# A change to a kernel

A Trainium2 kernel in raw Bass. Each change is traced through the code before it is run; then its result is given, and at the end why.

## The inputs

From the reference program:

~~~python
D_MODEL = 1024
BATCH = 1
SEQ = 256
DEPTH = 2
N_MIXERS = 4
N_PER_MIXER = tuple((DEPTH - m + N_MIXERS - 1) // N_MIXERS for m in range(N_MIXERS))
PLE_DIM = 256
ROPE_THETA = 10000.0
EPS = 1e-6
Q_BLOCK = 128
D_FF = (-((-8 * D_MODEL) // 3) + 255) // 256 * 256
GLA_HEADS = 4
GLA_DK = D_MODEL // 2
GLA_DV = D_MODEL
GLA_HK = GLA_DK // GLA_HEADS
GLA_HV = GLA_DV // GLA_HEADS
GLA_RANK = 16
GLA_TAU = 16.0
GLA_CHUNK = 64
GLA_IN = 2 * GLA_DK + 2 * GLA_DV + 2 * GLA_RANK
DIFF_HEAD_DIM = 64
DIFF_HEADS = D_MODEL // (2 * DIFF_HEAD_DIM)
DIFF_IN = 3 * D_MODEL
SSD_D_INNER = 2 * D_MODEL
SSD_HEAD_DIM = 64
SSD_HEADS = SSD_D_INNER // SSD_HEAD_DIM
SSD_GROUPS = 8
SSD_STATE = 128
SSD_CONV = 5
SSD_CHUNK = 128
SSD_CONV_DIM = SSD_D_INNER + 2 * SSD_GROUPS * SSD_STATE
SSD_IN = SSD_D_INNER + SSD_CONV_DIM + 2 * SSD_HEADS
DIL_PAIRS = ((128, 1), (512, 4), (2048, 16))
DIL_GROUPS = len(DIL_PAIRS)
DIL_HEADS = 16
DIL_HEAD_DIM = 64
DIL_WIDTH = DIL_HEADS * DIL_HEAD_DIM
def setup_inputs(seed=0):
    out = dict(first_inputs(seed))
    for name, value in second_inputs(seed + 1).items():
        if name != "x":
            out[name + "_2"] = value
    return out
def setup_inputs(seed=0):
    import zlib
    import numpy as np
    out = dict(_drawn_inputs(seed))
    spreads = {}
    factors = {'ple_norm': 4.369,
     'gla_b_gate_f': 8.0,
     'gla_b_gate_b': 8.0,
     'diff_lam_q1': 4.683,
     'diff_lam_k1': 6.922,
     'diff_lam_q2': 3.745,
     'diff_lam_k2': 6.36,
     'norm_g_2': 4.069,
     'q_norm_g_2': 8.0,
     'k_norm_g_2': 8.0}
    for name, (base, spread) in spreads.items():
        noise = np.random.default_rng([zlib.crc32(name.encode()), seed]).standard_normal(out[name].shape)
        drawn = base * np.exp(spread * noise) if base else spread * noise
        out[name] = jnp.asarray(drawn.astype(out[name].dtype))
    for name, factor in factors.items():
        out[name] = (out[name] * factor).astype(out[name].dtype)
    return out
~~~

## The kernel

This version passes the check below. Parts that the changes do not touch are left out, as marked.

~~~python
import math
from contextlib import ExitStack
import numpy as np
import concourse.bass as bass
from concourse import mybir
from concourse.alu_op_type import AluOpType as ALU
F32 = mybir.dt.float32
F32R = mybir.dt.float32r
U32 = mybir.dt.uint32
ACT = mybir.ActivationFunctionType
AXX = mybir.AxisListType.X
P = 128
SEQ, D = 256, 1024
TT = SEQ // P
KT = D // P
NW = 512
# ... lines 17 to 25 left out
GLA_H, GLA_HK, GLA_HV, GLA_C, GLA_R = 4, 128, 256, 64, 16
GLA_K = GLA_H * GLA_HK
GLA_TAU = 16.0
# ... lines 29 to 48 left out
TILES += [IN] * 8 + OUT
MB_OUT = MB_IN + 8
END = [0]
for _n in TILES:
    END.append(END[-1] + _n)
UNITS = END[-1]
Z_COLS = 2 * GLA_R * KT
PACE, SLOTS, RING = 4, 12, 8
Z_AT = 4
WARM, KEEP = 4, 2
AHEAD = 6
PAIRED = (FFN_IN0, FFN_IN1, CV_IN, MB_IN)
LAST = ((0, 0, NW), (1, 0, NW // 2), (1, NW // 2, NW))
PIECES = ("gla0 q0", "gla0 q1", "gla1 q0", "gla1 q1", "mix0 h1", "mix0 q0", "mix0 q1", "ple0 q1", "gate0 t0", "gate0 t1", "df q1", "mix1 h1", "mix1 q0", "mix1 q1", "ple1 q1", "gate1 t0", "gate1 t1",
          "cv q0", "cv q1", "mb h1", "mb q0", "mb q1")
GATE_ORDER = ((0, 0), (0, 1), (1, 0), (0, 2), (0, 3))
PAIR_ORDER = ((0, 0), (0, 1), (1, 0), (1, 1), (0, 2), (0, 3), (1, 2), (1, 3))
ORDERS = dict.fromkeys((FFN_IN0, FFN_IN1, MB_IN), ((0, 0), (1, 0), (0, 1), (1, 1), (0, 2), (0, 3), (1, 2), (1, 3)))
ORDERS[DF_IN] = ((0, 0), (0, 1), (0, 2), (1, 0), (0, 3), (1, 1), (1, 2), (1, 3))
def piece(name):
    return PIECES.index(name)
def slot(name):
    return int(name[-1])
def turn(name):
    return sum(slot(other) == slot(name) for other in PIECES[:piece(name) + 1])
def order_of(tile):
    return ORDERS[tile] if tile in ORDERS else PAIR_ORDER
def done_at(tile):
    return END[tile + 1] + (2 if tile in PAIRED else 1 if tile == DF_IN else 0)
def plan(first, tiles, steps, ends_first=False):
    base = END[first]
    found = [(base + u, 1, n, step, arg) for u, row in steps.items() for n, (step, arg) in enumerate(row)]
    found += [(END[first + t + 1], 0 if ends_first else 2, 0, "tile", t) for t in range(tiles)]
    return [(u, step, arg) for u, _, _, step, arg in sorted(found, key=lambda x: x[:3])]
GLA_ORDER = {
    "pe": (
        (4, "zT", 0), (5, "z4", 0), (7, "gates", 0), (16, "scores", 0),
# ... lines 86 to 97 stand in the diff
DF_ORDER = {
    "pe": (
        (1, "second", 0), (11, "qkT", 0), (11, "qkT", 1), (12, "qkT", 2), (13, "scores", 0), (13, "qkT", 3),
        (13, "scores", 1), (16, "scores", 2), (16, "aT", 0), (18, "qkT", 4), (18, "scores", 3), (18, "aT", 1),
        (19, "qkT", 5), (20, "qkT", 6), (20, "qkT", 7), (20, "scores", 4), (20, "aT", 2), (21, "scores", 5),
        (21, "av", 0), (21, "aT", 3), (21, "av", 1), (21, "scores", 6), (22, "scores", 7), (22, "aT", 4),
        (24, "pair", 0), (24, "av", 2), (24, "av", 3), (25, "aT", 5), (25, "av", 4), (25, "aT", 6), (25, "av", 5),
        (25, "aT", 7), (26, "pair", 1), (26, "av", 6), (26, "av", 7), (27, "pair", 2), (28, "pair", 3),),
    "act": (
        (5, "tile", 0), (8, "tile", 1), (11, "qkT", 0), (12, "qkT", 1), (12, "tile", 2), (12, "qkT", 2),
        (13, "qkT", 3), (14, "scores", 0), (15, "scores", 1), (16, "tile", 3), (16, "aT", 0), (16, "scores", 2),
        (18, "qkT", 4), (18, "aT", 1), (18, "scores", 3), (18, "qkT", 5), (19, "qkT", 6), (19, "qkT", 7),
        (20, "tile", 4), (20, "scores", 4), (20, "aT", 2), (20, "scores", 5), (20, "aT", 3), (21, "av", 1),
        (21, "scores", 6), (21, "aT", 4), (24, "scores", 7), (24, "pair", 0), (24, "tile", 5), (24, "av", 3),
        (24, "aT", 5), (25, "aT", 6), (26, "av", 5), (26, "aT", 7), (26, "pair", 1), (27, "av", 7), (28, "pair", 2),
        (28, "pair", 3),),
    "dve": (
        (5, "rope", 0), (6, "more", 0), (6, "sums", 0), (8, "rope", 1), (8, "sums", 1), (8, "more", 1),
        (9, "unit", 1), (11, "sums", 2), (11, "rope", 2), (11, "more", 2), (11, "scores", 0), (12, "scores", 1),
        (13, "soft", 0), (16, "unit", 2), (17, "scores", 2), (17, "soft", 1), (17, "rope", 3), (17, "scores", 3),
        (17, "sums", 3), (17, "more", 3), (18, "soft", 2), (19, "scores", 4), (19, "soft", 3), (19, "scores", 5),
        (19, "soft", 4), (21, "scores", 6), (22, "osums", 0), (22, "scores", 7), (22, "norm", 0), (22, "soft", 5),
        (22, "soft", 6), (23, "pair", 0), (23, "osums", 1), (23, "soft", 7), (24, "norm", 1), (25, "osums", 2),
        (25, "pair", 1), (26, "norm", 2), (27, "osums", 3), (27, "norm", 3), (27, "pair", 2), (28, "pair", 3),),
    "pool": (
        (4, "sums", 0), (8, "sums", 1), (12, "sums", 2), (16, "sums", 3), (21, "osums", 0), (24, "osums", 1),
        (26, "osums", 2), (28, "osums", 3),),
}
DF_SCORED_AT = {arg: u for u, step, arg in DF_ORDER["pe"] if step == "scores"}
DF_S_BANKS = [(4, 5) if _h % 2 == 0 else tuple(2 * ((DF_IN + DF_SCORED_AT[_h] // 4 + 1) % 2) + _m for _m in range(2))
              for _h in range(DF_H)]
MB_QK = (0, 1, 3, 4)
MB_PAIRS, MB_GROUPS = MB_H // 2, MB_H // 4
MB_S_BANKS = [(6, 7) if _i in (1, 2) else (4, 5) for _i in range(MB_PAIRS)]
MB_ORDER = {
    "pe": (
        (11, "qkT", 0), (12, "qkT", 1), (13, "scores", 0), (13, "scores", 1), (18, "scores", 2), (18, "scores", 3),
        (22, "qkT", 2), (22, "av", 0), (22, "pT", 4), (22, "av", 1), (24, "qkT", 3), (24, "pT", 5), (25, "av", 2), (25, "scores", 4), (27, "scores", 5),
        (28, "av", 3), (28, "scores", 6), (30, "pT", 10),
        (31, "zT", 0), (31, "zT", 1), (31, "pT", 11), (31, "av", 4), (31, "av", 5), (31, "pT", 12),
        (31, "scores", 7), (31, "pT", 13), (33, "av", 6), (33, "pT", 14), (34, "pT", 15), (34, "zT", 2),
        (34, "zT", 3), (34, "av", 7),),
    "act": (
        (3, "tile", 0), (6, "tile", 1), (8, "qkT", 0), (10, "qkT", 1), (12, "tile", 2), (13, "exp", 0),
        (14, "exp", 1), (15, "exp", 2), (16, "tile", 3), (16, "exp", 3), (16, "exp", 4), (18, "exp", 5),
        (20, "tile", 4), (20, "exp", 6), (20, "exp", 7), (22, "qkT", 2), (22, "pT", 4), (22, "oT", 0), (24, "tile", 5),
        (24, "qkT", 3), (24, "pT", 5), (25, "exp", 8), (26, "exp", 9), (27, "exp", 10), (28, "tile", 6),
# ... lines 145 to 147 left out
        (35, "zT", 3), (36, "yhi", 3),),
    "dve": (
        (3, "sums", 0), (8, "unit", 0), (8, "sums", 1), (8, "unit", 1), (12, "max", 0), (12, "max", 1),
        (13, "blk", 0), (13, "max", 2), (14, "blk", 1), (15, "blk", 2), (16, "sums", 2), (17, "max", 3),
        (17, "max", 4), (17, "max", 5), (17, "blk", 3), (18, "unit", 2), (18, "max", 6),
        (18, "max", 7), (19, "sums", 3), (20, "blk", 6), (21, "blk", 7), (22, "unit", 3), (25, "max", 8),
# ... lines 154 to 161 left out
T_BANKS = (4, 5, 6, 7)
# ... lines 163 to 170 left out
        self.sem, self.value = sem, {}
    def up(self, name, by=1):
# ... lines 173 to 177 left out
def build(nc, stream, x, p, cols_d, rows_d, consts_d, wgate_d, out):
    ctx = ExitStack()
    with ctx:
        def sb(name, shape, dt=F32, scope=ctx):
            return scope.enter_context(nc.sbuf_tensor(name, shape, dt))
        sems = {}
        def sem(name):
            if name not in sems:
                sems[name] = ctx.enter_context(nc.semaphore(name))
            return sems[name]
        bank = [ctx.enter_context(nc.psum_tensor(f"bank{b}", [P, NW], F32)) for b in range(8)]
# ... lines 189 to 195 left out
        Y = (sb("y_hi", [P, KT, SEQ], F32R), sb("y_lo", [P, KT, SEQ], F32R))
        PT = (sb("p_hi", [P, 2, SEQ], F32R), sb("p_lo", [P, 2, SEQ], F32R))
        p_tok = sb("p_tok", [P, 2, TT, PLE])
        cols = sb("cols", [P, N_COLS])
        consts = sb("consts", [P, N_CONST])
        rows = sb("rows", [P, N_ROWS])
        junk = sb("junk", [P, NW])
        stats = sb("stats", [P, 8, 2, TT])
        ms = sb("ms", [P, 8, 2, TT])
        rstd = sb("rstd", [P, 8, TT])
        neg_half = sb("neg_half", [P, 16])
        spare = sb("spare", [P, TT])
        sb("to_128_of_256", [P, 56])
        ident = consts[:, K_ID:K_ID + P]
        def phase():
            return ExitStack()
        s = phase()
        qk_tok = sb("gla_qk_tok", [P, 2, TT, GLA_K], scope=s)
        la = sb("gla_log_a", [P, TT, 2 * GLA_K], scope=s)
        qkT = sb("gla_qkT", [P, 2, GLA_H * SEQ], scope=s)
        qE = sb("gla_qE", [P, 2, GLA_H * SEQ], scope=s)
        kE = sb("gla_kE", [P, 2, GLA_H * SEQ], scope=s)
        gv = sb("gla_v", [P, TT, D], scope=s)
        gr = sb("gla_r", [P, TT, D], scope=s)
        gtmp = sb("gla_tmp", [P, 4, NW], scope=s)
        wg = sb("gla_wgate", [P, GLA_K], scope=s)
        warm, zR = gr[:, 0, 0:SEQ], gr[:, 0, SEQ:2 * SEQ]
        zT = gr[0:4 * GLA_R + 1, 0, 2 * SEQ:3 * SEQ]
        spread = gr[0:4 * GLA_R + 1, 0, 3 * SEQ:3 * SEQ + P]
        factor = gr[:, 1, 0:SEQ]
        wz = sb("gla_wz", [P, KT, 2, 2 * GLA_R], F32R, scope=s)
        decay = sb("gla_decay", [P, 2, GLA_H * 4], scope=s)
        oss = sb("gla_oss", [P, 3, TT * GLA_H], scope=s)
        s.close()
        kD = qk_tok[:, :, :, :].rearrange("p a t n -> p a (t n)")
        la4 = la[:, :, :].rearrange("p t (g n) -> p (t g) n", n=NW)
        edges = kD[:, 1, 0:NW + GLA_C]
# ... lines 233 to 239 stand in the diff
        mid = sb("ffn_mid", [P, 2, 2, TT, P], scope=s)
        blk = sb("ffn_blk", [P, 2, NW], scope=s)
        land = sb("ffn_land", [P, 2, P // B, P], scope=s)
        hblk = sb("h_blk", [P, 2 * NW], scope=s)
        hland = sb("h_land", [P, P // B, 2 * P], scope=s)
        s.close()
        s = phase()
        sig = sb("ple_gate", [P, TT, NW], scope=s)
        gated = sb("ple_gated", [P, TT, NW], scope=s)
        s.close()
        s = phase()
        dtok = sb("df_tok", [P, 2, TT, NW], scope=s)
        rot = sb("df_rot", [P, 2, 2, TT, P], scope=s)
        dsq65 = sb("df_sq", [P, TT, 8, DF_HD + 1], scope=s)
        dp = sb("df_p", [P, 2, 2, TT, SEQ], scope=s)
        daT = sb("df_aT", [P, 4, NW], scope=s)
        dm2 = sb("df_m2", [P, TT, NW], scope=s)
        dT = sb("df_qkT", [P, 2, DF_H, SEQ], scope=s)
        dv = sb("df_v", [P, TT, D], scope=s)
        do = sb("df_o", [P, TT, D], scope=s)
        dss = sb("df_ss", [P, 3, TT * 8], scope=s)
        dqr = sb("df_q_rstd", [P, 2, TT * 8], scope=s)
        dstat = sb("df_stat", [P, DF_H, 16], scope=s)
        lam = sb("df_lam", [P, 8], scope=s)
        s.close()
        spare_p = dm2[:, :, :].rearrange("p t (m n) -> p t m n", m=2)
        o_p = [do[:, :, n * NW:(n + 1) * NW].rearrange("p t (m n) -> p m t n", m=2) for n in range(2)]
        dp_ = [dp[:, n, :, :, :] for n in range(2)]
        DF_P = (dp_[0], dp_[1], o_p[0], o_p[1], dp_[0], dp_[1], spare_p, dp_[0])
        DF_P_AFTER = (None, None, None, None, 0, 1, None, 4)
        dsq = dsq65[:, :, :, :].rearrange("p t a e -> p t (a e)")
        osq = dsq[:, :, 0:4 * (P + 1)].rearrange("p t (a e) -> p t a e", a=4)
        s = phase()
        cact = sb("cv_act", [P, 2, TT, 2, P], scope=s)
        cprod = sb("cv_prod", [P, 2, 2, TT, P], scope=s)
        cu = sb("cv_u", [P, 2, SEQ + CONV_K - 1], scope=s)
        cc = sb("cv_c", [P, 4, SEQ], scope=s)
# ... lines 277 to 310 left out
        yblk = qE[:, :, :].rearrange("p d n -> p (d n)").rearrange("p (s n) -> p s n", s=4)
        yland = kE[:, :, :].rearrange("p d n -> p (d n)").rearrange("p (s i n) -> p s i n", s=4, i=P // B)
# ... lines 313 to 464 left out
        def _(pool):
# ... lines 466 to 469 left out
            def power(src, mean, dst, n, scale, eps=EPS):
                step(nc.gpsimd.tensor_scalar(mean, src, scale, eps, ALU.mult, ALU.add))
# ... lines 472 to 519 left out
            for _, what, arg in df_order("pool"):
                if what == "sums":
# ... lines 522 to 565 left out
        def _(act):
            c = Count(sem)
            pos = [0]
            A = nc.scalar.activation
            def split_to(end):
                for u in range(pos[0], min(end, UNITS)):
# ... lines 572 to 574 left out
                    A(whi[:, u % RING, :], raw[:, u % SLOTS, :], ACT.Copy).then_inc(sem("w_hi"), 1)
                pos[0] = max(pos[0], min(end, UNITS))
            def lhs_hi(dst, gain, banks, kt0=None):
                kt0 = 2 * (banks[0] - T_BANKS[0]) if kt0 is None else kt0
                for n, b in enumerate(banks):
                    c.wait(act, "lhs_filled", c.up("lhs_filled"))
                    kt = kt0 + 2 * n
                    for k in range(2):
                        scale = 1.0 if gain is None else gain(kt + k)
                        last = A(dst[0][:, kt + k, :], bank[b][:, k * SEQ:(k + 1) * SEQ], ACT.Copy, scale=scale)
# ... lines 585 to 587 left out
            def pair_hi(gain, dst, name, kt0):
                q = slot(name)
                act.wait_ge(sem(f"g_land{q}"), 16 * turn(name))
                for k in range(2):
                    A(dst[0][:, kt0 + k, :].rearrange("p (t i b) -> p t i b", t=TT, b=B),
                      landed(name).rearrange("p i (k t b) -> p k t i b", k=2, t=TT)[:, k], ACT.Copy,
                      scale=gain(kt0 + k)).then_inc(sem("g_hi"), 1)
# ... lines 595 to 611 left out
            def square(j, half, t):
                c.wait(act, "stats", c.value.get("stats", 0))
                A(junk[:, :], h[:, t, half * HALF:(half + 1) * HALF], ACT.Square,
# ... lines 615 to 618 left out
                split_to(END[first] + 2 + AHEAD)
                lhs_hi(dst, norm_gain(j), (4,))
                squares(j, 0)
                split_to(END[first + 1] + 1 + AHEAD)
                pair_hi(norm_gain(j), dst, "mb h1", 2)
                squares(j, 1)
                second_hi(j, dst, "mb", END[first + 1])
            def evacuate(tile, j, dst, width, signal, func=ACT.Copy, scale=None):
                act.wait_ge(sem("rstd"), j + 1)
                c.wait(act, "w_used", done_at(tile))
                for t in range(TT):
                    A(dst(t), bank[2 * (tile % 2) + t][:, 0:width], func,
                      scale=(scale if scale is not None else rstd[:, j, :])[:, t:t + 1]).then_inc(sem(signal), 1)
            nc.scalar.dma_start(raw[:, 1, 0:NW], stream[1][:, 0:NW]).then_inc(sem("raw_first"), 16)
            nc.scalar.dma_start(raw[:, 1, NW:], stream[1][:, NW:]).then_inc(sem("raw1"), 16)
            nc.scalar.dma_start(raw[:, 0, 0:Z_COLS], stream[0][:, 0:Z_COLS]).then_inc(sem("raw0"), 16)
            def head_squares(tile, j, sq, n, sig_ss, signal):
                for k in range(TT):
                    if n:
                        act.wait_ge(sem(sig_ss), TT * (n - 1) + k + 1)
                    A(sq[:, k, :, 0:DF_HD], bank[2 * (tile % 2) + k][:, :].rearrange("p (a e) -> p a e", a=8), ACT.Square,
                      scale=rstd[:, j, k:k + 1]).then_inc(sem(signal), 1)
            act.wait_ge(sem("raw_first"), 16)
            A(whi[:, 1, 0:NW], raw[:, 1, 0:NW], ACT.Copy).then_inc(sem("w_hi_first"), 1)
            act.wait_ge(sem("raw1"), 16)
            A(whi[:, 1, NW:], raw[:, 1, NW:], ACT.Copy).then_inc(sem("w_hi"), 1)
            act.wait_ge(sem("raw0"), 16)
            A(wz[:, :, 0, :], raw[:, 0, 0:Z_COLS].rearrange("p (k n) -> p k n", k=KT), ACT.Copy)\
                .then_inc(sem("w_hi"), 1)
            pos[0] = 2
            act.wait_ge(sem("cols_in"), 16)
            c.up("lhs_filled")
            for n in range(1, KT // 2):
                lhs_hi(X, norm_gain(0), (T_BANKS[n],))
                split_to(n + 2)
                if n < 3:
                    for k in (2 * n - 2, 2 * n - 1):
                        act.wait_ge(sem(f"x_in{k}"), 16)
                    squares(0, n - 1)
            def gla_tile(t):
                half = slice((t - 3) // 2 * NW, ((t - 3) // 2 + 1) * NW)
                if t % 2 == 1:
                    evacuate(GLA_IN + t, 0, lambda k: gv[:, k, half], NW, "gla_in")
                else:
                    evacuate(GLA_IN + t, 0, lambda k: gr[:, k, half], NW, "gla_in", func=ACT.Silu)
            for u, step, arg in gla_order("act"):
                split_to(u + AHEAD + (-1 if step == "tile" else 1))
                if step == "tile":
# ... lines 667 to 677 stand in the diff
                        A(gtmp[:, g, :], gtmp[:, g, :], ACT.Ln, bias=1.0).then_inc(sem("gla_ln"), 1)
                elif step == "cumulate":
                    for g in (2 * arg, 2 * arg + 1):
# ... lines 681 to 689 stand in the diff
                    A(cross[:, arg, 0:GLA_K], bank[X_BANK[arg]][:, :], ACT.Copy).then_inc(sem("gla_cross"), 1)
                elif step == "out":
                    act.wait_ge(sem("gla_head"), arg + 1)
                    for t in range(TT):
                        c.wait(act, "gla_sq", c.value.get("gla_sq", 0))
                        A(junk[:, 0:GLA_HV], bank[O_BANK[arg]][:, t * GLA_HV:(t + 1) * GLA_HV], ACT.Square,
                          accum_out=oss[:, 0, t * GLA_H + arg:t * GLA_H + arg + 1]).then_inc(sem("gla_sq"), 1)
                        c.up("gla_sq")
                elif step == "yhi":
                    pair_hi(gla_gain, Y, f"gla{arg // 2} q{arg % 2}", 2 * arg)
            def ffn(n, src):
                tin, tout, tple = layer(n)
                j = 3 * n + 1
                mixer_lhs(j, src, tin - 4)
                def tile(t):
                    split_to(done_at(t) + AHEAD)
                    c.wait(act, "w_used", done_at(t))
                    for k in range(TT):
                        A(sg[:, (t - tin) % 2, k, :], bank[2 * (t % 2) + k][:, 0:256], ACT.Silu,
                          scale=rstd[:, j, k:k + 1]).then_inc(sem("ffn_silu"), 1)
                        c.up("ffn_silu")
                act.wait_ge(sem("rstd"), j + 1)
                for t in range(tin, tin + 3):
                    tile(t)
                for t in range(tin + 3, tin + FT):
                    tile(t)
                split_to(END[tout] + 5 + AHEAD)
                act.wait_ge(sem("p_land"), 2 * 16)
                for k in range(2):
                    A(PT[0][:, k, :].rearrange("p (t i b) -> p t i b", t=TT, b=B), p_parts(n, k), ACT.Copy)\
                        .then_inc(sem("pT_hi"), 1)
                j += 1
                split_to(END[tout + 1] + 3 + AHEAD)
                squares(j, 0)
                split_to(END[tout + 1] + 4 + AHEAD)
                act.wait_ge(sem("h_land"), 16 * (n + 1))
                for kt in range(4):
                    A(src[0][:, kt, :].rearrange("p (t i b) -> p t i b", t=TT, b=B),
                      hland[:, :, :].rearrange("p i (k t b) -> p k t i b", k=4, t=TT)[:, kt], ACT.Copy,
                      scale=norm_gain(j)(kt)).then_inc(sem("h_hi"), 1)
# ... lines 730 to 734 left out
                A(spare[:, n:n + 1], cols[:, 0:1], ACT.Sigmoid)
                act.wait_ge(sem("rstd"), j + 1)
                for half in range(2):
# ... lines 738 to 743 left out
                    for k in range(TT):
                        A(sig[:, k, :], bank[(4 if half else 2 * (t % 2)) + k][:, :], ACT.Sigmoid, scale=rstd[:, j, k:k + 1])\
                            .then_inc(sem("ple_sig"), 1)
                    if half == 0:
                        split_to(END[t + 2] + 2 + AHEAD)
                        squares(j + 1, 0)
                        for k in range(TT):
                            act.wait_ge(sem(f"g_land{k}"), 16 * turn(f"gate{n} t{k}"))
                            for kt in range(4):
                                last = A((Y if src is X else X)[0][:, kt, k * P:(k + 1) * P].rearrange("p (i b) -> p i b", b=B),
                                         sland[:, k, :, kt * B:(kt + 1) * B], ACT.Copy, scale=norm_gain(j + 1)(kt))
# ... lines 755 to 776 left out
            def df_qkT(n):
                act.wait_ge(sem("df_T_filled"), n + 1)
                hd = 4 * (n // 4) + 2 * (n % 2)
                A(dT[:, (0, 1, 1, 0)[n // 2], hd:hd + 2, :],
                  bank[DF_T_BANK[n % 2]][:, :].rearrange("p (a s) -> p a s", a=2), ACT.Copy).then_inc(sem("df_T"), 1)
            def df_exp(hd):
# ... lines 783 to 786 left out
                for m in range(2):
                    act.wait_ge(sem("df_max"), 4 * hd + 2 * (m + 1))
                    for q in range(TT):
                        col = q * 8 + 2 * (hd % 4) + m
                        A(DF_P[hd][:, m, q, :], bank[DF_S_BANKS[hd][m]][:, q * SEQ:(q + 1) * SEQ], ACT.Exp,
                          scale=dqr[:, hd // 4, col:col + 1], bias=dstat[:, hd, 4 + 2 * m + q:5 + 2 * m + q],
                          accum_out=dstat[:, hd, 8 + 2 * m + q:9 + 2 * m + q]).then_inc(sem("df_exp"), 1)
            def df_copy(hd):
# ... lines 795 to 797 left out
                A(daT[:, hd % 4, :], bank[6][:, :], ACT.Copy).then_inc(sem("df_aT"), 1)
            def df_out(hd):
# ... lines 800 to 808 left out
                A(osq[:, :, 2 * (n % 2):2 * (n % 2) + 2, 0:P], b[:, :].rearrange("p (q a e) -> p q a e", q=TT, a=2),
                  ACT.Square, scale=by * (2 * DF_HD) ** -0.5)
                A(osq[:, :, 2 * (n % 2):2 * (n % 2) + 2, P], dstat[:, 2 * n:2 * n + 2, 8:10].rearrange("p a q -> p q a"),
                  ACT.Square, scale=by * EPS ** 0.5).then_inc(sem("df_osq"), 1)
                A(do[:, :, (hd - 1) * P:(hd + 1) * P], b[:, :].rearrange("p (q n) -> p q n", q=TT),
                  ACT.Copy).then_inc(sem("df_o"), 1)
            for u, step, arg in df_order("act"):
# ... lines 816 to 818 left out
                elif step == "qkT":
                    df_qkT(arg)
                elif step == "scores":
                    if arg == 0:
                        act.wait_ge(sem("df_lam"), 2)
                        A(lam[:, 2:4], lam[:, 0:2], ACT.Exp).then_inc(sem("df_lamexp"), 1)
# ... lines 825 to 832 left out
            def conv_tile(t):
                split_to(done_at(t) + (3 if t == CV_IN else AHEAD))
                c.wait(act, "w_used", done_at(t))
                for k in range(TT):
                    A(cact[:, (t - CV_IN) % 2, k, 0, :], bank[2 * (t % 2) + k][:, 2 * P:3 * P], ACT.Copy,
                      scale=rstd[:, 6, k:k + 1])
                    A(cact[:, (t - CV_IN) % 2, k, 1, :], bank[2 * (t % 2) + k][:, 3 * P:4 * P], ACT.Silu,
                      scale=rstd[:, 6, k:k + 1]).then_inc(sem("cv_act"), 1)
# ... lines 841 to 859 left out
            def mb_qkT(m):
                for b in range(2):
                    act.wait_ge(sem("mb_T_filled"), 2 * m + b + 1)
                    blk = 4 * (m // 2) + 2 * b
                    A(mT[:, m % 2, blk:blk + 2, :], bank[4 + b][:, :].rearrange("p (a s) -> p a s", a=2),
                      ACT.Copy, scale=mgain[:, m % 2:m % 2 + 1]).then_inc(sem("mb_T"), 1)
            def mb_exp(hd):
# ... lines 867 to 871 left out
                for q in range(TT):
                    lo, hi = (0, P) if q == 0 else (P, 3 * P)
                    A(mp[:, hd % 4, lo:hi], ms2[:, hd % 2, lo:hi], ACT.Exp, bias=mstat[:, hd % 2, 2 + q:3 + q],
                      accum_out=msum[:, q, hd:hd + 1]).then_inc(sem("mb_exp"), 1)
            def mb_copy(hd):
# ... lines 877 to 879 left out
                A(mpT[:, hd % 4, :], bank[6][:, 0:3 * P], ACT.Copy).then_inc(sem("mb_pT"), 1)
            def mb_oT(g):
                act.wait_ge(sem("mb_av"), 2 * (g + 1))
                A(moT[:, 2 * g:2 * g + 2, :], bank[7][:, :].rearrange("p (k s) -> p k s", k=2), ACT.Copy)\
                    .then_inc(sem("mb_oT"), 1)
            def mb_zT_last():
                act.wait_ge(sem("mb_zT_filled"), MB_GROUPS)
                act.wait_ge(sem("mb_ss"), TT * 4)
                A(mzT, bank[5][:, :], ACT.Copy).then_inc(sem("mb_zT"), 1)
            def mb_yhi(g):
                for k in (2 * g, 2 * g + 1):
                    act.wait_ge(sem("mb_y"), k + 1)
                    A(Y[0][:, k, :], moT[:, k, :], ACT.Copy).then_inc(sem("mb_yhi"), 1)
            act.wait_ge(sem("mb_gain"), 1)
            for u, step, arg in mb_order("act"):
# ... lines 895 to 897 left out
                elif step == "qkT":
# ... lines 899 to 905 left out
                elif step == "zT":
# ... lines 907 to 911 left out
        def _(dve):
# ... lines 913 to 921 left out
            def lhs_lo(dst, gain, banks, kt0=None):
                kt0 = 2 * (banks[0] - T_BANKS[0]) if kt0 is None else kt0
# ... lines 924 to 984 left out
                pair_lo(norm_gain(j), dst, name + " h1", 2)
                pair_blk(name + " q1", news, 6, False)
                second_lo(j, dst, f"mix{(j - 1) // 3}", END[out + 4])
            V.memset(warm[:, :], 0.0).then_inc(sem("warm"), 1)
            V.memset(edges, 1.0).then_inc(sem("gla_edges"), 1)
            V.memset(zT[4 * GLA_R:4 * GLA_R + 1, :], 1.0).then_inc(sem("gla_ones"), 1)
            V.memset(spread[:, :], 0.0).then_inc(sem("gla_spread"), 1)
            V.memset(gtmp[:, 2, 0:P], 1.0).then_inc(sem("gla_diag"), 1)
            dve.wait_ge(sem("gla_edges"), 1)
            V.memset(edges.rearrange("p (a i) -> p a i", i=GLA_C)[:, :, 0:1], 0.0).then_inc(sem("gla_edges"), 1)
            dve.wait_ge(sem("ident"), 1)
            dve.wait_ge(sem("gla_spread"), 1)
            for part in (0, 32):
                for d in range(2):
                    V.tensor_copy(spread[part:part + 32, d * 64:(d + 1) * 64].rearrange("p (t n) -> p t n", t=TT)[:, :, 0:GLA_R],
                                  ident[part:part + 32, part + d * GLA_R:part + (d + 1) * GLA_R].unsqueeze(1)
                                  .to_broadcast([32, TT, GLA_R])).then_inc(sem("gla_spread"), 1)
            V.memset(spread[4 * GLA_R:4 * GLA_R + 1, :].rearrange("p (g n) -> p g n", g=4)[:, :, GLA_R:GLA_R + 1], 1.0)\
                .then_inc(sem("gla_spread"), 1)
            dve.wait_ge(sem("cols_in"), 16)
            dve.wait_ge(sem("lhs_filled"), 1)
            for k in range(2):
                V.tensor_scalar(X[0][:, k, :], bank[T_BANKS[0]][:, k * SEQ:(k + 1) * SEQ], norm_gain(0)(k), None,
                                ALU.mult).then_inc(sem(("x_first", "lhs_hi")[k]), 1)
            for n in range(KT // 2):
                lhs_lo(X, norm_gain(0), (T_BANKS[n],))
                if n == 0:
                    dve.wait_ge(sem("w_hi"), 1)
                    V.tensor_tensor(wlo[:, 1, :], raw[:, 1, :], whi[:, 1, :].bitcast(F32), ALU.subtract)\
                        .then_inc(sem("w_lo"), 1)
                    pos[0] = 2
                    dve.wait_ge(sem("w_hi"), 2)
                    V.tensor_tensor(wz[:, :, 1, :], raw[:, 0, 0:Z_COLS].rearrange("p (k n) -> p k n", k=KT),
                                    wz[:, :, 0, :].bitcast(F32), ALU.subtract).then_inc(sem("w_lo"), 1)
                split_to(n + 2)
            def decays(d):
                return decay[:, d, :].rearrange("p (a s) -> p a s", s=4)
# ... lines 1022 to 1031 stand in the diff
                for ch, at in (((0, 1), (0, 1)), ((1, 3), (2, 4))) if d == 0 else (((3, 4), (3, 4)), ((1, 3), (0, 2))):
                    V.tensor_tensor(s4[:, :, at[0]:at[1], :], k4[:, :, ch[0]:ch[1], :],
                                    decays(d)[:, :, ch[0]:ch[1]].unsqueeze(3).to_broadcast([P, GLA_H, ch[1] - ch[0], GLA_C]),
                                    ALU.mult).then_inc(sem("gla_kD"), 1)
                dve.wait_ge(sem("gla_kD"), 3 * d + 1)
                V.tensor_tensor(s4[:, :, 1 + d, :], s4[:, :, 3 * d, :],
                                decays(d)[:, :, 1 + d].unsqueeze(2).to_broadcast([P, GLA_H, GLA_C]), ALU.mult)\
                    .then_inc(sem("gla_kD"), 1)
            def gla_far(d):
                q4 = qE[:, d, :].rearrange("p (a s i) -> p a s i", a=GLA_H, s=4)
                f4 = qEE[:, d, :].rearrange("p (a s i) -> p a s i", a=GLA_H, s=2)
                near, far, at = ((2, 3, 0), (1, 0, 1))[d]
                dve.wait_ge(sem("gla_gated"), 6)
                V.tensor_copy(f4[:, :, at, :], q4[:, :, near, :]).then_inc(sem("gla_qEE"), 1)
                V.tensor_tensor(f4[:, :, 1 - at, :], q4[:, :, far, :],
                                decays(d)[:, :, near].unsqueeze(2).to_broadcast([P, GLA_H, GLA_C]), ALU.mult)\
                    .then_inc(sem("gla_qEE"), 1)
            def gla_probs(t):
                if t == 0:
                    dve.wait_ge(sem("gla_gated"), 6)
                    dve.wait_ge(sem("consts_in"), 16)
                    V.memset(consts[GLA_C:P, K_MASK + P:K_MASK + P + GLA_C], 1.0).then_inc(sem("gla_mask"), 1)
                    dve.wait_ge(sem("gla_mask"), 1)
                dve.wait_ge(sem("gla_scores"), TT * t + 1)
                V.tensor_copy(probs[:, t, :], bank[S_BANK[t][0]][:, :]).then_inc(sem("gla_probs"), 1)
                dve.wait_ge(sem("gla_scores"), TT * t + 2)
                dve.wait_ge(sem("gla_probs"), TT * t + 1)
                mask = consts[:, K_MASK + P:K_MASK + 2 * P].bitcast(U32).unsqueeze(1).to_broadcast([P, GLA_H, P])
                V.copy_predicated(probs[:, t, :].rearrange("p (a i) -> p a i", a=GLA_H), mask,
                                  bank[S_BANK[t][1]][:, :].rearrange("p (a i) -> p a i", a=GLA_H))\
                    .then_inc(sem("gla_probs"), 1)
            def gla_y(hd):
                dve.wait_ge(sem("gla_rstd"), hd + 1)
                dve.wait_ge(sem("gla_in"), 8 + 4 * (hd // 2))
                for t in range(TT):
                    at = slice(hd * GLA_HV, (hd + 1) * GLA_HV)
                    V.scalar_tensor_tensor(gr[:, t, at], bank[O_BANK[hd]][:, t * GLA_HV:(t + 1) * GLA_HV],
                                           oss[:, 2, t * GLA_H + hd:t * GLA_H + hd + 1], gr[:, t, at],
                                           ALU.mult, ALU.mult).then_inc(sem("gla_y"), 1)
            for u, step, arg in gla_order("dve"):
                split_to(u + 1 if step in ("zT", "z4") else u + AHEAD - 2 if step == "tile" else u + AHEAD)
                if step == "zT":
                    dve.wait_ge(sem("rstd"), 1)
                    for t in range(TT):
                        V.tensor_scalar(gtmp[:, t, 0:P], ident, rstd[:, 0, t:t + 1], None, ALU.mult)\
                            .then_inc(sem("gla_diag"), 1)
                    dve.wait_ge(sem("gla_diag"), 3)
                    dve.wait_ge(sem("gla_z_filled"), 1)
                    V.tensor_copy(zT[0:64, :], bank[6][0:64, 0:SEQ]).then_inc(sem("gla_z"), 1)
                    dve.wait_ge(sem("gla_factors"), 1)
                    dve.wait_ge(sem("gla_z"), 1)
                    V.tensor_tensor(zT[0:64, :], zT[0:64, :], bank[4][0:64, 0:SEQ], ALU.mult)
                    V.tensor_copy(factor, bank[4][:, 0:SEQ]).then_inc(sem("gla_zT"), 1)
                elif step == "tile":
                    dve.wait_ge(sem("gla_zT"), 1)
                    dve.wait_ge(sem("w_used"), done_at(GLA_IN + arg))
                    for k in range(2):
                        V.scalar_tensor_tensor(qkT[:, arg - 1, k * NW:(k + 1) * NW].rearrange("p (a s) -> p a s", a=2),
                                               bank[2 * (arg % 2) + k][:, :].rearrange("p (a s) -> p a s", a=2),
                                               GLA_HK ** -0.5 if arg == 1 else 1.0,
                                               factor.unsqueeze(1).to_broadcast([P, 2, SEQ]),
                                               ALU.mult, ALU.mult).then_inc(sem("gla_in"), 1)
# ... lines 1094 to 1099 stand in the diff
                        V.scalar_tensor_tensor(la4[:, g, :], bank[T_BANKS[g]][:, :], 0.0, gtmp[:, g, :],
                                               ALU.min, ALU.subtract).then_inc(sem("gla_la"), 1)
                elif step == "sums":
                    dve.wait_ge(sem("gla_edges"), 2)
                    for g in (2 * arg, 2 * arg + 1):
                        dve.wait_ge(sem("gla_la"), g + 1)
                        run, held = la4[:, g, :], edges[:, arg:arg + NW]
                        if arg:
                            run, held = run[:, ::-1], held[:, ::-1]
                        V.tensor_tensor_scan(run, held, run, 0.0, ALU.mult, ALU.add).then_inc(sem("gla_cum"), 1)
                elif step == "cumulate":
                    gla_grown(arg)
                elif step == "scores":
                    gla_probs(arg)
                elif step == "far":
                    gla_far(arg)
                elif step == "y":
                    gla_y(arg)
                    dve.wait_ge(sem("gla_y"), 2 * arg + 2)
                    pair_blk(f"gla{arg // 2} q{arg % 2}", 0, 2 * arg, False, src=gr)
                elif step == "ylo":
                    pair_lo(gla_gain, Y, f"gla{arg // 2} q{arg % 2}", 2 * arg)
            parts_out(GLA_OUT, 1, X)
            def ffn(n, src):
                tin, tout, tple = layer(n)
                j = 3 * n + 1
                def product(t):
                    split_to(done_at(t) + AHEAD)
                    for k in range(TT):
                        c.wait(dve, "ffn_silu", c.up("ffn_silu"))
                        V.scalar_tensor_tensor(mid[:, (t - tin) % 2, :, k, :],
                                               bank[2 * (t % 2) + k][:, 256:512].rearrange("p (k n) -> p k n", k=2),
                                               rstd[:, j, k:k + 1],
                                               sg[:, (t - tin) % 2, k, :].rearrange("p (k n) -> p k n", k=2),
                                               ALU.mult, ALU.mult).then_inc(sem("ffn_mid"), 1)
                        c.up("ffn_mid")
                    blocks(t)
# ... lines 1137 to 1331 left out
            for u, step, arg in df_order("dve"):
                split_to(u + AHEAD)
                if step == "sums":
# ... lines 1335 to 1340 left out
                elif step == "scores":
# ... lines 1342 to 1372 left out
            def conv_parts(t, blk, at, last=False):
                par = (t - CV_IN) % 2
                split_to(at + AHEAD)
                if last:
                    dve.wait_ge(sem("cv_T_filled"), 1)
                    part = [bank[T_BANKS[par]][:, m * SEQ:(m + 1) * SEQ].rearrange("p (t i b) -> p t i b", t=TT, b=B)
# ... lines 1379 to 1446 left out
            def mb_zn(g):
# ... lines 1448 to 1451 left out
                z4 = mz[:, :, g * SEQ:(g + 1) * SEQ].rearrange("p q (a e) -> p q a e", a=4)
                V.tensor_tensor(z4, z4, mrec[:, :, 4 * g:4 * g + 4].unsqueeze(3).to_broadcast([P, TT, 4, MB_HD]),
# ... lines 1454 to 1471 left out
            for u, step, arg in mb_order("dve"):
                split_to(u + AHEAD)
                if step == "sums":
# ... lines 1475 to 1500 left out
        def _(pe):
# ... lines 1502 to 1591 left out
            def lhs_T(src, banks, kt0=None):
                need = []
                kt0 = 2 * (banks[0] - T_BANKS[0]) if kt0 is None else kt0
# ... lines 1595 to 1636 left out
            def x_T(n):
                pe.wait_ge(sem(f"x_in{n}"), 16)
                return lhs_T(h, (T_BANKS[n],))
# ... lines 1640 to 1653 left out
            def z_factors():
                pe.wait_ge(sem("gla_diag"), 3)
                claim(4)
                for t in range(TT):
                    last = T.matmul(bank[4][:, t * P:(t + 1) * P], gtmp[:, 2, 0:P],
                                    gtmp[:, t, 0:P], start=True, stop=True)
                last.then_inc(sem("gla_factors"), 1)
                free[4] = ("gla_zT", 1)
            def z_spread():
# ... lines 1663 to 1666 left out
                T.matmul(bank[5][:, 0:SEQ], spread[:, :], zT[:, :], start=True, stop=True)\
                    .then_inc(sem("gla_z4_filled"), 1)
                free[5] = ("gla_z4", 1)
            def pre_gates():
                pe.wait_ge(sem("gla_z4"), 1)
                pe.wait_ge(sem("wg_in"), 8 * 16)
                for g in range(4):
                    claim(T_BANKS[g])
                for k in range(2):
                    for g in range(4):
                        r, hd = slice(32 * g, 32 * g + GLA_R + 1), 2 * (g % 2) + k
                        last = T.matmul(bank[T_BANKS[g]][:, k * SEQ:(k + 1) * SEQ], wg[r, hd * P:(hd + 1) * P], zR[r, :],
                                        start=True, stop=True)
                        if k == 1:
                            last.then_inc(sem("gla_pre"), 1)
                            free[T_BANKS[g]] = ("gla_la", g + 1)
            def gla_cross(d):
# ... lines 1684 to 1687 left out
                for hd in range(GLA_H):
                    last = T.matmul(bank[b][:, hd * P:(hd + 1) * P], kD[:, d, hd * SEQ + GLA_C:hd * SEQ + 3 * GLA_C],
# ... lines 1690 to 1692 left out
            def gla_scores(t):
                pe.wait_ge(sem("gla_gated"), 6)
                for d in range(2):
                    claim(S_BANK[t][d])
                    for hd in range(GLA_H):
                        for half in range(2):
                            at = slice(hd * SEQ + t * P + half * GLA_C, hd * SEQ + t * P + (half + 1) * GLA_C)
                            to = hd * P + half * GLA_C
                            T.matmul(bank[S_BANK[t][d]][half * GLA_C:(half + 1) * GLA_C, to:to + GLA_C],
                                     kE[:, d, at], qE[:, d, at], start=True, stop=True, skip_group_check=True)
                pe.wait_ge(sem("gla_kD"), 6)
                for hd in range(GLA_H):
                    for d in range(2):
                        key, query = d * GLA_C, (1 - d) * GLA_C
                        k0 = hd * SEQ + GLA_EDGE[t] * GLA_C
                        q0 = hd * SEQ + t * P + query
                        last = T.matmul(bank[S_BANK[t][d]][key:key + GLA_C, hd * P + query:hd * P + query + GLA_C],
                                        kD[:, d, k0:k0 + GLA_C], qE[:, d, q0:q0 + GLA_C],
# ... lines 1711 to 1714 left out
            def gla_o(hd):
                b = O_BANK[hd]
                pe.wait_ge(sem("gla_probs"), 4)
                if hd % 2 == 0:
                    pe.wait_ge(sem("gla_in"), 6 + 2 * hd)
                claim(b)
                for t in range(TT):
# ... lines 1722 to 1726 left out
                    last = T.matmul(bank[b][:, at], cross[:, 1 - t, hd * P:(hd + 1) * P],
# ... lines 1728 to 1731 left out
            def gla_beside(u):
                if u == Z_AT:
                    z_product()
                for at, step, arg in gla_order("pe"):
                    if at != u:
                        continue
                    if step == "zT":
                        z_factors()
                    elif step == "z4":
                        z_spread()
                    elif step == "gates":
                        pre_gates()
                    elif step == "cross":
                        gla_cross(arg)
                    elif step == "scores":
# ... lines 1747 to 1749 left out
            product(GLA_IN + 1, X, "gla_in", need=need, beside=gla_beside, turned=True,
                    inside=lambda u: x_T(u) if u < KT // 2 else None)
            product(GLA_IN + 2, X, "gla_in", beside=gla_beside, turned=True)
            for t in range(3, 7):
                product(GLA_IN + t, X, "gla_in", beside=gla_beside)
# ... lines 1755 to 1832 left out
            def df_beside(u):
                for at, step, arg in df_order("pe"):
# ... lines 1835 to 1839 left out
                    elif step == "qkT":
                        df_T(arg)
                    elif step == "scores":
# ... lines 1843 to 1854 left out
            def cv_T(t):
                b = T_BANKS[(t - CV_IN) % 2]
# ... lines 1857 to 1942 left out
            def mb_beside(u):
                for at, step, arg in mb_order("pe"):
                    if at != u:
                        continue
                    if step == "qkT":
                        mb_T(arg)
                    elif step == "scores":
# ... lines 1950 to 1954 left out
                    elif step == "zT":
# ... lines 1956 to 1974 left out
def _constants():
    i = np.arange(P)
    same = (i[:, None] // GLA_C) == (i[None, :] // GLA_C)
# ... lines 1978 to 2028 left out
~~~

## The check

Each version is built for the chip and then run in the instruction-level simulator with its race detector on. The run must end, and the outputs must be finite and agree with the reference within bounds. A version can fail by a data race, a semaphore race, a deadlock, NaN or inf, wrong values, a read of memory that it has not written, or a refusal by the build. The simulator fills memory that was never written with NaN and refuses most reads of bytes that still belong to an earlier tile.

## Change 1, to the kernel above

~~~diff
--- before.py
+++ after.py
@@ -86,12 +86,12 @@
         (17, "scores", 1), (17, "cross", 0), (17, "cross", 1), (18, "out", 0), (18, "out", 1),
         (22, "out", 2), (22, "out", 3),),
     "act": (
-        (6, "expabs", 0), (7, "ln", 0), (9, "cumulate", 0), (10, "cumulate", 1), (13, "tile", 3), (17, "cross", 0),
+        (5, "expabs", 0), (6, "ln", 0), (9, "cumulate", 0), (9, "cumulate", 1), (13, "tile", 3), (17, "cross", 0),
         (17, "cross", 1), (18, "out", 0), (18, "tile", 4), (19, "out", 1), (21, "tile", 5), (22, "yhi", 0), (22, "yhi", 1),
         (23, "out", 2), (24, "out", 3), (26, "tile", 6), (27, "yhi", 2), (28, "yhi", 3),),
     "dve": (
-        (4, "zT", 0), (4, "tile", 1), (5, "z4", 0), (6, "ln", 0), (7, "sums", 0), (7, "ln", 1), (7, "sums", 1), (9, "tile", 2),
-        (9, "cumulate", 0), (10, "cumulate", 1), (11, "far", 0), (11, "far", 1), (15, "scores", 0),
+        (4, "zT", 0), (4, "tile", 1), (5, "z4", 0), (5, "gates", 0), (7, "ln", 0), (7, "sums", 0), (7, "ln", 1), (7, "sums", 1),
+        (9, "tile", 2), (9, "cumulate", 0), (9, "cumulate", 1), (10, "far", 0), (10, "far", 1), (15, "scores", 0),
         (16, "scores", 1), (19, "y", 0), (20, "y", 1), (23, "ylo", 0), (23, "ylo", 1), (25, "y", 2), (25, "y", 3),
         (27, "ylo", 2), (28, "ylo", 3),),
 }
@@ -233,7 +233,8 @@
         cross = la[:, :, :].rearrange("p t n -> p (t n)").rearrange("p (d n) -> p d n", d=2)
         probs = qkT[:, 0, :].rearrange("p (t n) -> p t n", t=TT)
         qEE = qkT[:, 1, :].rearrange("p (d n) -> p d n", d=2)
-        grown = gtmp[:, :, :].rearrange("p (e a) n -> p e (a n)", e=2)
+        pairs = gtmp[:, :, :].rearrange("p (e a) n -> p e (a n)", e=2)
+        grown = ((pairs[:, 0, :], pairs[:, 1, :]), (gr[:, 0, :], kD[:, 1, :]))
         s = phase()
         M = (sb("mid_hi", [P, FKT, SEQ], F32R, scope=s), sb("mid_lo", [P, FKT, SEQ], F32R, scope=s))
         sg = sb("ffn_silu", [P, 2, TT, 256], scope=s)
@@ -667,11 +668,8 @@
                     gla_tile(arg)
                 elif step == "expabs":
                     for g in range(4):
-                        act.wait_ge(sem("gla_pre"), g + 1)
-                        A(gtmp[:, g, :], bank[T_BANKS[g]][:, :], ACT.Abs).then_inc(sem("gla_abs"), 1)
-                    for g in range(4):
                         act.wait_ge(sem("gla_abs"), g + 1)
-                        A(gtmp[:, g, :], gtmp[:, g, :], ACT.Exp, scale=-1.0).then_inc(sem("gla_expabs"), 1)
+                        A(gtmp[:, g, :], gtmp[:, g, :], ACT.Exp).then_inc(sem("gla_expabs"), 1)
                 elif step == "ln":
                     for g in range(4):
                         act.wait_ge(sem("gla_expabs"), g + 1)
@@ -681,9 +679,9 @@
                         act.wait_ge(sem("gla_cum"), g + 1)
                         act.wait_ge(sem("gla_la"), 4)
                         if arg:
-                            act.wait_ge(sem("gla_gated"), 3)
+                            act.wait_ge(sem("gla_cum"), 4)
                         for e, sign in enumerate((1.0, -1.0)):
-                            A(grown[:, e, (g % 2) * NW:(g % 2 + 1) * NW], la4[:, g, :], ACT.Exp, scale=sign / GLA_TAU)\
+                            A(grown[arg][e][:, (g % 2) * NW:(g % 2 + 1) * NW], la4[:, g, :], ACT.Exp, scale=sign / GLA_TAU)\
                                 .then_inc(sem("gla_exp"), 1)
                 elif step == "cross":
                     act.wait_ge(sem("gla_cross_filled"), arg + 1)
@@ -1022,10 +1020,10 @@
             def gla_grown(d):
                 dve.wait_ge(sem("gla_in"), 4)
                 dve.wait_ge(sem("gla_exp"), 4 * (d + 1))
-                V.tensor_tensor(qE[:, d, :], qkT[:, 0, :], grown[:, 0, :], ALU.mult).then_inc(sem("gla_gated"), 1)
-                V.tensor_tensor(kE[:, d, :], qkT[:, 1, :], grown[:, 1, :], ALU.mult).then_inc(sem("gla_gated"), 1)
+                V.tensor_tensor(qE[:, d, :], qkT[:, 0, :], grown[d][0], ALU.mult).then_inc(sem("gla_gated"), 1)
+                V.tensor_tensor(kE[:, d, :], qkT[:, 1, :], grown[d][1], ALU.mult).then_inc(sem("gla_gated"), 1)
                 edge = GLA_C - 1 if d == 0 else 0
-                V.tensor_copy(decay[:, d, :], grown[:, 0, :].rearrange("p (a i) -> p a i", i=GLA_C)[:, :, edge])\
+                V.tensor_copy(decay[:, d, :], grown[d][0].rearrange("p (a i) -> p a i", i=GLA_C)[:, :, edge])\
                     .then_inc(sem("gla_gated"), 1)
                 dve.wait_ge(sem("gla_gated"), 3 * (d + 1))
                 k4, s4 = (x[:, d, :].rearrange("p (a s i) -> p a s i", a=GLA_H, s=4) for x in (kE, kD))
@@ -1094,6 +1092,11 @@
                 elif step == "z4":
                     dve.wait_ge(sem("gla_z4_filled"), 1)
                     V.tensor_copy(zR[:, :], bank[5][:, 0:SEQ]).then_inc(sem("gla_z4"), 1)
+                elif step == "gates":
+                    for g in range(4):
+                        dve.wait_ge(sem("gla_pre"), g + 1)
+                        V.tensor_scalar(gtmp[:, g, :].bitcast(U32), bank[T_BANKS[g]][:, :].bitcast(U32), 0x80000000, None,
+                                        ALU.bitwise_or).then_inc(sem("gla_abs"), 1)
                 elif step == "ln":
                     for g in (2 * arg, 2 * arg + 1):
                         dve.wait_ge(sem("gla_ln"), g + 1)
~~~

### Trace

1. Hunks in order.
- ACT order: "expabs" moves from 6 to 5, "ln" from 7 to 6, "cumulate" 1 from 10 to 9.
- DVE order: new ("gates", 0) at 5, "ln" 0 at 7, "cumulate" 1 at 9, both "far" at 10.
- `grown` becomes a pair of pairs: gtmp halves for d=0, `gr[:, 0, :]` and `kD[:, 1, :]` for d=1.
- ACT "expabs": the Abs loop over banks 4-7 goes, and the Exp loses `scale=-1.0`.
- ACT "cumulate" 1: the wait on `gla_gated` 3 becomes `gla_cum` 4, and the destination becomes `grown[arg][e]`.
- DVE `gla_grown`: three reads take `grown[d]`.
- DVE "gates": a U32 OR from banks 4-7 into gtmp, incrementing `gla_abs`.

2. Shapes of `grown`. gtmp is [P,4,512], so `pairs` is [P,2,1024] and each half is [P,1024]. `gr[:, 0, :]` is [P,1024], since gr is [P,TT,1024]. kD is qk_tok [P,2,2,512] merged to [P,2,1024], so `kD[:, 1, :]` is [P,1024]. The slices (g%2)*512 are 0:512 and 512:1024. The rearrange into 16 groups of 64 matches the 16 columns of `decay[:, d, :]`. All shapes agree.

3. Is the arithmetic kept? Setting bit 31 of x gives -|x|, and Exp with scale 1 gives exp(-|x|), which is the old Abs followed by scale -1. Ln with bias 1.0 and `min(x,0) - ln` then follow unchanged. The values are the same.

4. Is the OR legal? It has one PSUM input, one SBUF output, 4-byte dtype, on VectorE. The Trainium skill's page on DVE scalar operands says that in raw-bit mode AND/OR/XOR are exact on the 32-bit lane and an immediate is a raw 32-bit pattern. The form with a scalar, None and one op already appears in `V.tensor_scalar(gtmp[:, t, 0:P], ident, ..., None, ALU.mult)`. How the builder encodes the Python integer 0x80000000 is not printed, so a small doubt stays.

5. Does "gates" overwrite gtmp bytes still in use? gtmp holds the diagonals read by PE in `z_factors`. DVE waited for `gla_factors` 1 in its "zT" step, earlier on the same queue, and PE increments that on its last factor matmul. The DVE writes of the diagonals were waited for through `gla_diag` 3. That hazard closes.

6. PSUM ordering. PE increments `gla_pre` once per bank, on the k=1 matmuls of g=0,1,2,3. The Trainium skill's TensorE page says matmuls complete in program order. DVE at g=0 waits for 1 and reads bank 4; at g=3 it waits for 4 and reads bank 7. PE may still be writing bank 5 while DVE reads bank 4, but they are different banks. `free[T_BANKS[g]] = ("gla_la", g + 1)` holds the next claim until the later DVE read of that bank. With Abs gone, ACT has no read of these banks here, so a collision between two readers is also excluded.

7. Semaphore counts. `gla_abs` now rises by four from DVE alone, and ACT waits for 1..4. `gla_exp` rises by four per cumulate. With the `gla_gated` wait removed it may exceed 4 before DVE tests `gla_exp` ≥ 4. All increments come from ACT, a strict FIFO queue, with cumulate 0 first, so 4 still means that cumulate 0 finished. `gla_cum` reaches 4 from scans g=0..3, all on DVE.

8. Cumulate 0 into gtmp: ACT waits `gla_la` 4, so DVE's last read of gtmp by `la` is done. Cumulate 1 no longer touches gtmp, which is why the `gla_gated` 3 wait may go: `gla_grown(0)` reads gtmp while ACT writes gr and kD.

9. Cumulate 1 into `kD[:, 1, :]`. Its first 576 columns are `edges`. Scans read `edges[:, 0:512]` and `edges[:, 1:513]`. Could a scan still be reading? `act.wait_ge(sem("gla_cum"), 4)` stands before either Exp, and all four scans have then completed. `gla_grown(0)` writes only `kD[:, 0]`, which is disjoint. In `gla_grown(1)`, kE[:,1] reads `kD[:, 1]`; the writes to `s4` in `kD[:, 1]` come after `dve.wait_ge(sem("gla_gated"), 3 * (d + 1))`, value 6, which includes the kE product. Read then overwrite is ordered.

10. Cumulate 1 into `gr[:, 0, :]`: columns 0:512 are warm and zR, 512:768 zT, 768:896 spread. zR's readers are the pre-gate matmuls, done by `gla_pre` 4, which leads through `gla_abs`, `gla_expabs`, `gla_ln`, `gla_la` and `gla_cum` to ACT. zT and spread are read by `z_spread`, done by `gla_z4_filled`, which precedes zR itself. `factor` is `gr[:, 1, 0:SEQ]`, row 1, so DVE's later "tile" 2 still reads it intact. `warm` is read by lines left out; reads issued by PE before `pre_gates` are covered by its completion order, later ones cannot be seen.

11. Does ACT later overwrite `gr[:, 0, 0:512]` before DVE has read it? Tile 4 writes Silu there at 18. ACT's "out" 0 comes before it and waits `gla_head` 1; PE's `gla_o` waits `gla_probs` 4, and DVE's `gla_probs(0)` waits `gla_gated` 6. Both the qE product and the decay copy are inside that 6. The chain orders the overwrite.

12. Deadlock, by the split positions. DVE "gates" splits to 11, so units 8-10 need PE past units 0-2 and ACT's whi through 10. ACT splits to 12 before "expabs", needing unit 3 used. PE needs only wlo through 6 to reach `pre_gates` at 7, and `gla_z4` comes from DVE before "gates". DVE already has 0..7 after "tile" 1. PE runs, `gla_pre` rises, DVE writes `gla_abs`, and ACT goes on. ACT "ln" splits to 13, needing unit 4 used; DVE "ln" 0 splits to 13 and finds whi 11 and 12 made before ACT's Ln.

13. Middle stretch. DVE "tile" 2 splits to 13 and waits for its units, through 8. DVE cumulate splits to 15; ACT cumulate splits to 16, needing unit 7 used. DVE "far" splits to 16. PE can run through unit 15, which covers tile 3 and ACT's split to 18. DVE "scores" 0 then splits to 21, fed by ACT's split to 24 before "cross" 0, which needs unit 15 used. PE reaches `gla_scores(0)` at 16 with `gla_kD` 6 already raised. No cycle appears.

14. DVE neighbours of "gates": "z4" writes zR just before, which "gates" does not read. "ln" reads gtmp only after `gla_ln`, which is ordered after ACT's passes. `far` overwrites `qkT[:, 1]` after its own wait for `gla_gated` 6, as needed since the kE product reads it.

15. Weighing. No fault follows from the printed lines. The riskiest new access is the Exp of cumulate 1 into `gr[:, 0, :]` and `kD[:, 1, :]`, closed by `act.wait_ge(sem("gla_cum"), 4)` before the write and by `gla_gated` 6 after it. What remains open is hidden readers of `warm` and the encoding of the immediate. The forecast is a pass.

Verdict before the run: it passes the check (chance of passing: 83 in 100).

### Result

The version failed with a semaphore race.

~~~text
SemaphoreRace: Activation (I-1473) increments semaphore 170:gla_in from 4 to 5 and is not ordered after DVE (I-3115)'s wait for it >= 4, which can be met by DVE (I-3108) (incremented it to 3), DVE (I-3109) (incremented it to 4) and also by DVE (I-3108) (incremented it to 3) and this update: on hardware the wait may pass after either.
~~~

## Trying a fix

`gla_in` has two writers. DVE raises it to 2 in "tile" 1 and to 4 in "tile" 2 (I-3108 to 3, I-3109 to 4); ACT's "tile" 3 then raises it from 4 to 5 (I-1473). I-3115 is the wait `dve.wait_ge(sem("gla_in"), 4)` in `gla_grown(0)`. Before the change, ACT's "cumulate" 1 waited for `gla_gated` 3, which follows that wait, so "tile" 3 did too. Replacing it by `gla_cum` 4 set off the race: those scans precede DVE's "tile" 2. A repair that keeps this wait and the shared semaphore can put ACT's increment after I-3109 or after the wait. A wait for `gla_in` 4 in `gla_tile` at `t == 3` does the former; restoring `gla_gated` 3 would hold the Exp passes back again. `gla_exp` and `gla_cum` have one printed writer each.

~~~diff
--- before.py
+++ after.py
@@ -658,4 +658,6 @@
                     squares(0, n - 1)
             def gla_tile(t):
+                if t == 3:
+                    act.wait_ge(sem("gla_in"), 4)
                 half = slice((t - 3) // 2 * NW, ((t - 3) // 2 + 1) * NW)
                 if t % 2 == 1:
~~~

Only DVE's four increments can meet the new wait, and every ACT increment of `gla_in` follows it, so both waits in `gla_grown` become safe. No count changes. A deadlock is unlikely: DVE's "tile" 2 splits to 13, and ACT's "cumulate" steps have already split to 16. What remains is a fault the first message hid, most likely a left-out reader of `warm` racing with the Exp into `gr[:, 0, :]`, or the immediate's encoding. Chance of passing: 83 in 100.

The patched version passed the check.

The run confirms the cause and the new wait; the patched version was not run on a chip. The patch cures the fault: ACT's tile 3 increments now follow all four of DVE's. It gives up only the freedom of ACT's tile 3 to run ahead of DVE's "tile" 2, and keeps the change's earlier Exp passes. The left-out reader of `warm` that the forecast guessed at did not show as a fault.

## Why change 1 failed

The rule is that of a wait for at least a count: an increment that the wait did not count is safe when it is ordered after the wait, or after the increments that the wait counted. `gla_gated` 3 gave tile 3 the first order. Tile 3's own waits, `rstd` and `w_used`, give neither.

On a chip the wait would truly be weaker, because the engines run independently. Whether `kE` then reads stale `qkT[:, 1]` is unclear: a DVE product stands between, and the Trainium skill's VectorE page measured that one intervening DVE op removes such a stale read. Not run.

The trace in hindsight. Step 8 went wrong: "which is why the `gla_gated` 3 wait may go". It judged the removed wait only by the buffer gtmp and did not ask what else it ordered on ACT's queue. Step 7, "Semaphore counts", tested `gla_abs`, `gla_exp` and `gla_cum`, but no step visited `gla_in`, although `gla_grown` begins with a wait on it.

The print showed it. `evacuate(GLA_IN + t, 0, ..., "gla_in")` on ACT and `.then_inc(sem("gla_in"), 1)` in DVE "tile" share one semaphore, and (13, "tile", 3) follows cumulate 1 in ACT's order. Step 13 even had PE running on through unit 15, "which covers tile 3", without asking whether tile 3's increment could overtake tile 2's.

The split numbers of steps 12 and 13 recount correctly, and what step 7 says of its three semaphores holds. Step 15's finding of no fault falls with step 8 and with the semaphore that step 7 left out.

To carry over. When a change removes or replaces a wait, list every increment that it ordered, on that engine's queue and on engines that wait for that queue, and for each semaphore that more than one engine raises, check that the increment is still ordered after each wait for an earlier count, or after the increments which that wait counted.
